# A change to a kernel

A Trainium2 kernel in raw Bass. Each change is traced through the code before it is run; then its result is given, and at the end why.

## The inputs

From the reference program:

~~~python
D_MODEL = 1024
BATCH = 1
SEQ = 512
DEPTH = 1
N_MEM = 256
EPS = 1e-6
D_FF = 2816
HG_HEADS = 4
HG_DK = 128
HG_DV = 128
HG_CHUNK = 64
HG_K = HG_HEADS * HG_DK
HG_V = HG_HEADS * HG_DV
HG_COLS = 2 * HG_K + 2 * HG_V
DIL_GROUPS = ((128, 1), (512, 4), (2048, 16))
DIL_HEADS = 4
DIL_DH = 128
DIL_W = DIL_HEADS * DIL_DH
DIL_COLS = len(DIL_GROUPS) * 3 * DIL_W
ALIBI_HEADS = len(DIL_GROUPS) * DIL_HEADS
MEM_HEADS = 4
MEM_DH = 128
MEM_W = MEM_HEADS * MEM_DH
N_BRANCH = 3
GATE_COLS = N_BRANCH * D_MODEL
SPLITS = (HG_K, 2 * HG_K, 2 * HG_K + HG_V, HG_COLS, HG_COLS + DIL_COLS, HG_COLS + DIL_COLS + MEM_W)
D_IN = HG_COLS + DIL_COLS + MEM_W + GATE_COLS
GRID_W = 64
CTX_LEN = 256
N_MOD = 6
D_HY = 512
HY_ORDER = 2
HY_BANDS = 16
HY_EMB = 1 + 2 * HY_BANDS
HY_FFN = 64
HY_DECAY_TARGET = 1e-2
HY_FAST_PCT = 0.3
HY_SLOW_PCT = 1.5
NA_HEADS = 8
HEAD_DIM = 64
D_NA = NA_HEADS * HEAD_DIM
WIN_ROWS = 8
WIN_COLS = 16
ROPE_THETA = 10000.0
NEG_INF = -1e30
PEER_HEADS = 8
def setup_inputs(seed=0):
    out = dict(first_inputs(seed))
    for name, value in second_inputs(seed + 1).items():
        if name != "x":
            out[name + "_2"] = value
    return out
def setup_inputs(seed=0):
    import zlib
    import numpy as np
    out = dict(_drawn_inputs(seed))
    spreads = {}
    factors = {'b_gate': 8.0,
     'hg_lb_logits': 15.286,
     'mem_norm_w': 4.099,
     'ctx_2': 2.671,
     'norm1_g_2': 6.239,
     'norm2_g_2': 27.408,
     'b_in_2': 5.068,
     'hy_conv_b_2': 6.41,
     'hy_f1_b_2': 8.0,
     'hy_f2_b_2': 6.565,
     'hy_f3_b_2': 5.721,
     'hy_sin_freq_2': 8.0,
     'q_norm_g_2': 60.191,
     'k_norm_g_2': 64.0,
     'na_rpb_2': 64.0,
     'hg_norm_w': 2.929,
     'peer_w_q_2': 2.71,
     'peer_u_2': 3.21,
     'peer_v_2': 2.69}
    for name, (base, spread) in spreads.items():
        noise = np.random.default_rng([zlib.crc32(name.encode()), seed]).standard_normal(out[name].shape)
        drawn = base * np.exp(spread * noise) if base else spread * noise
        out[name] = jnp.asarray(drawn.astype(out[name].dtype))
    for name, factor in factors.items():
        out[name] = (out[name] * factor).astype(out[name].dtype)
    return out
~~~

## The kernel

This version passes the check below. Parts that the changes do not touch are left out, as marked.

~~~python
from contextlib import ExitStack
import numpy as np
import concourse.bass as bass
from concourse import mybir
F32 = mybir.dt.float32
F32R = mybir.dt.float32r
U32 = mybir.dt.uint32
ALU = mybir.AluOpType
ACT = mybir.ActivationFunctionType
AX_X = mybir.AxisListType.X
P = 128
TOK = 512
TT = TOK // P
D = 1024
DC = D // P
EPS = 1e-6
FF = 2816
FC = FF // P
# ... lines 19 to 23 left out
FB = 8
# ... lines 25 to 27 left out
EXP_GROUPS = 16
# ... lines 29 to 31 left out
SHARED = EXP_GROUPS - AHEAD
# ... lines 33 to 46 left out
PARTS = [
# ... lines 48 to 72 left out
def attention_steps(kind):
    steps = []
# ... lines 75 to 84 left out
def gate_parts(kind):
    return 4 if kind == "na" else 2
class Stepper:
    def __init__(self):
        self.step = 0
        self.told = 0
        self.block = 0
# ... lines 92 to 124 left out
def late_at(u):
    count, units = len(late_operations()), UNIT * (EXP_GROUPS - 1)
# ... lines 127 to 141 left out
        self.engine, self.sem, self.n, self.turn = engine, sem, 0, 0
# ... lines 143 to 146 left out
def program(nc, a):
    with ExitStack() as ctx:
        cache = {}
        def sem(name):
            if name not in cache:
                cache[name] = ctx.enter_context(nc.semaphore(name))
            return cache[name]
# ... lines 154 to 196 left out
        FH = place("hidden_hi", [P, FC, TOK], F32R, A0)
        FL = place("hidden_lo", [P, FC, TOK], F32R, A0 + FC * 2048)
# ... lines 199 to 207 left out
        ROWS = {"f1": (UR, UT), "d1": (URD, UTD), "f2": (UR[:2], UT), "q": (URW, UTW)}
# ... lines 209 to 240 left out
        MG = place("merge_gates", [P, 2, 6, TOK], F32, A0)
# ... lines 242 to 252 left out
        F0 = A0 + FC * 4096
# ... lines 254 to 272 left out
        HZ = place("hy_z", [P, 2, TOK], F32, W1 + 16384)
        HCV = place("hy_conv", [P, 2, TOK], F32, W1 + 24576)
        HTM = place("hy_token_major", [P, 3, TT, TOK], F32, W1 + 28672)
        XF2 = place("operand_2", [P, DC, TOK], F32, W1)
        SH = place("signal_hi", [P, TT, TOK], F32R, W1)
        SL = place("signal_lo", [P, TT, TOK], F32R, W1 + 8192)
        HY = place("hy_out", [P, HYC, TOK], F32, W1 + 16384)
        SPH = place("spectrum_hi", [P, FB, TOK], F32R, x_at)
        SPL = place("spectrum_lo", [P, FB, TOK], F32R, x_at + 16384)
# ... lines 282 to 359 left out
        block = ctx.enter_context(nc.Block())
        @block.sync
        def _(sp):
# ... lines 363 to 376 left out
            def part(name, first=0, count=None):
                n0, src = START[name] + first, a["w_" + name]
                count = (dict(PARTS)[name] - first if count is None else count)
                done = 0
                if name in ("hg", "dil", "mq", "memkv", "gate1", "merge1", "wout1", "hyz", "naqkv"):
                    while done < count:
                        unit(src[first + done], n0 + done, (n0 + done) % RING)
                        copy_values()
                        done += 1
                if name == "hyk":
                    for u in DFT_UNITS:
                        unit(src[u], n0 + done, (n0 + done) % RING)
                        done += 1
                while count - done >= 8 and n0 + done < RING:
                    unit(src[first + done], n0 + done, (n0 + done) % RING)
                    done += 1
                turns = (count - done) // RING
                if turns > 1:
                    with sp.Fori(0, turns) as i:
                        for u in range(RING):
                            n = n0 + done + u
                            unit(src[first + done + u + RING * i], n + RING * i, n % RING)
                    done += turns * RING
                while done < count:
                    unit(src[first + done], n0 + done, (n0 + done) % RING)
                    done += 1
# ... lines 403 to 411 left out
            part("ffn1_gu", RING, 4 * FC - RING)
            for name, _ in PARTS[1:-3]:
                part(name)
            part("peer_ahead", 0, BY_TILE * TT + RING)
# ... lines 416 to 432 left out
            part("peer", RING)
            part("peer_out")
# ... lines 435 to 438 left out
        @block.gpsimd
        def _(pool):
# ... lines 441 to 455 left out
            def gather(k):
                which, s = sources[k]
                if k == 0:
                    pool.wait_ge(sem("values_copied"), 16 * 8 * EXP_GROUPS)
                    for part in TABLE:
                        into = len(ROWS[part][1])
                        for i in range(into):
                            pool.wait_ge(sem(f"table_stored_{part}{i}"), 64 * len(TABLE[part]) // into)
# ... lines 464 to 483 left out
                    gather(k)
            assert not after
        @block.tensor
        def _(pe):
# ... lines 488 to 494 stand in the diff
            def block_(kc, hi, lo, width=TOK, gate=False, in_loop=False, piece=None, ready=None,
                       bank=None, order=None):
                b = st.block % 4 if bank is None else bank
                for k in range(kc) if piece is None else piece:
                    if ready:
                        ready(k)
                    if st.step % UNIT == 0:
                        pe.wait_ge(sem("lo_ready"), st.units_(st.step // UNIT + 1))
                    if k == 0 and not in_loop:
                        claim(b)
                    slot, col = (st.step // UNIT) % RING, st.step % UNIT
                    if order:
                        col += order[k] - k
                    wh = HI[:, slot, col * P:(col + 1) * P]
                    wl = LO[:, slot, col * P:(col + 1) * P]
                    out = BANK[b][:, 0:width]
                    pe.matmul(out, wh, hi(k), start=(k == 0), stop=False)
                    pe.matmul(out, wh, lo(k), start=False, stop=False)
                    ins = pe.matmul(out, wl, hi(k), start=False, stop=(k == kc - 1))
                    st.step += 1
                    if st.step % UNIT == 0 or k == kc - 1:
                        ins.then_inc(sem("pe_steps"), st.step - st.told)
                        st.told = st.step
                if piece is not None and piece[-1] < kc - 1:
                    return
                if bank is None:
                    st.block += 1
                if gate:
                    n["gate"] += 1
                    owner[b] = ("gate_ready", n["gate"])
                elif not in_loop:
                    n["freed"] += 1
                    owner[b] = ("block_free", n["freed"])
            def x_ops():
                return (lambda k: XH[:, k, :]), (lambda k: XL[:, k, :])
# ... lines 530 to 534 left out
            def pieces_of(total):
                base = n.get("operand", 0)
                n["operand"] = base + total
                return lambda k: pe.wait_ge(sem("operand_ready"), base + k + 1)
            def sums(pieces, matrix, width, bank=4):
# ... lines 540 to 546 left out
                owner[bank] = ("sum_read", n["sum"])
            def sum_piece(c, bank=4):
# ... lines 549 to 554 left out
                if c == DC - 1:
                    n["sum"] += 1
                    owner[bank] = ("sum_read", n["sum"])
            def added_sums():
# ... lines 559 to 567 left out
                owner[4] = ("sum_read", n["sum"])
            def blocks_together(count, hi, lo, ready, in_loop=False):
                u0, b0 = st.step // UNIT, st.block
                if not in_loop:
                    for i in range(count):
                        claim((b0 + i) % 4)
                for k in range(DC):
                    ready(k)
                    for i in range(count):
# ... lines 577 to 588 left out
                st.step += UNIT * count
                st.told = st.step
                st.block += count
                if not in_loop:
                    for i in range(count):
                        n["freed"] += 1
                        owner[(b0 + i) % 4] = ("block_free", n["freed"])
            def two_blocks(kc, hi, lo, ready):
                u0, b0 = st.step // UNIT, st.block
                assert st.step % UNIT == 0 and kc == UNIT
                for i in range(2):
                    claim((b0 + i) % 4)
                for k in range(kc):
                    ready(k)
                    for i in range(2):
                        if k == 0:
                            pe.wait_ge(sem("lo_ready"), u0 + i + 1)
                        slot, out = (u0 + i) % RING, BANK[(b0 + i) % 4][:]
                        wh, wl = HI[:, slot, k * P:(k + 1) * P], LO[:, slot, k * P:(k + 1) * P]
                        pe.matmul(out, wh, hi(k), start=(k == 0), stop=False)
                        pe.matmul(out, wh, lo(k), start=False, stop=False)
                        ins = pe.matmul(out, wl, hi(k), start=False, stop=(k == kc - 1))
                        if k == kc - 1:
                            ins.then_inc(sem("pe_steps"), UNIT)
                st.step += UNIT * 2
                st.told = st.step
                st.block += 2
                for i in range(2):
                    n["freed"] += 1
                    owner[(b0 + i) % 4] = ("block_free", n["freed"])
            def sum_pair(matrix, bank):
# ... lines 620 to 626 left out
                owner[bank] = ("sum_read", n["sum"])
            def turn(sources):
# ... lines 629 to 635 left out
                owner[b] = ("turned", n["turn"])
            def filter_layer(layer):
# ... lines 638 to 645 left out
                owner[6] = ("layer_read", layer + 1)
            def ffn(name):
                ready = pieces_of(DC)
                hi, lo = x_ops()
# ... lines 650 to 652 left out
                ada = name == "ffn1"
                per = 8 if ada else 4
                def two_pairs(i):
                    first = isinstance(i, int) and i == 0
                    for u in range(4):
                        if u % 2 == 0:
                            wait(pe, sem("block_free"), freed + 4 * i + u - 2)
                        if first and not ada and u < 3:
                            if u == 0:
                                blocks_together(3, hi, lo, ready, in_loop=True)
                        else:
                            block_(DC, hi, lo, in_loop=True, ready=ready if first and u == 0 else None)
# ... lines 665 to 674 left out
                turns = FC // 2
                with pe.Fori(2, turns) as i:
                    st.units = per * (i - 2)
                    two_pairs(i)
                st.units = 0
# ... lines 680 to 693 stand in the diff
                        n["square"] += 1
                        pe.wait_ge(sem("square_used"), n["square"])
                        sums(DC, ONES, NMEM, bank=5)
                    if name == "ffn2" and m in LAYER_AFTER:
                        filter_layer(LAYER_AFTER.index(m))
                n["square"] += DC - (2 if name == "ffn2" else 1)
                added_sums()
            def gate_block(part=0, parts=1):
                size = DC // parts
                block_(DC, *x_ops(), gate=True, bank=n["beside"] % 2,
# ... lines 704 to 709 stand in the diff
                for j in range(2):
                    k = 2 * u + j
                    w = slice(j * TOK, j * TOK + TOK)
                    pe.matmul(BANK[5][0:4, :], CP[:, k, :], HI[:, slot, w], start=(k == 0), stop=False)
                    ins = pe.matmul(BANK[5][0:4, :], CP[:, k, :], LO[:, slot, w], start=False, stop=(k == DC - 1))
                ins.then_inc(sem("pe_steps"), UNIT)
                st.step += UNIT
                st.told = st.step
            def ada_fold(g):
                pe.wait_ge(sem("ada_rows_ready"), g + 1)
                if not isinstance(g, int) or g:
                    pe.wait_ge(sem("ada_added"), g)
                for m in range(4):
                    ins = pe.matmul(BANK[6][:, 2 * m:2 * m + 2], AR[0:4, m * P:(m + 1) * P],
                                    VEC[0:4, VCOL["fold"]:VCOL["fold"] + 2], start=True, stop=True)
# ... lines 725 to 732 stand in the diff
                        if kind == "dil":
                            lhs, rhs = DZ[:, g, q0:q0 + P], DZ[:, 3 + g, k0:k1]
                        elif kind == "mem":
                            lhs, rhs = MQ[:, h, q0:q0 + P], MKV[:, h, k0:k1]
                        else:
                            r0, c = 64 * (h % 2), h // 2
                            lhs = NZ[r0:r0 + 64, c, q0:q0 + P]
                            rhs = NZ[r0:r0 + 64, 4 + c, :] if g == 0 else CK[r0:r0 + 64, c, :]
                        pe.matmul(BANK[b][:, 0:k1 - k0], lhs, rhs, start=True, stop=True)\
                            .then_inc(sem("score_ready"), 1)
                        n["piece"] += 1
                        owner[b] = ("score_read", n["piece"])
                def values(step, h, t, ranges):
                    probs = (NS if kind == "na" else DS)[:, n["prob"] % 2]
# ... lines 747 to 749 left out
                    for g, (k0, k1) in enumerate(ranges):
                        for k in range(k0, k1, P):
                            if kind == "dil":
                                v = DV[:, g, k // P, :]
                            elif kind == "mem":
# ... lines 755 to 763 left out
                    r0, rows = (64 * (h % 2), 64) if kind == "na" else (0, P)
                    groups = [keys[i:i + 4] for i in range(0, len(keys), 4)]
                    base_ = n["turn"]
                    turn([probs[:, c:c + P] for c, _ in groups[0]])
                    for i, group in enumerate(groups):
# ... lines 769 to 775 stand in the diff
                                            (NP if kind == "na" else DP)[:, n["ag"] % 2, j * P:(j + 1) * P],
                                            start=(i == 0 and j == 0),
                                            stop=(i == len(groups) - 1 and j == len(group) - 1))
                        ins.then_inc(sem("group_used"), 1)
                        n["ag"] += 1
                    n["ov"] += 1
# ... lines 782 to 788 stand in the diff
                values(len(steps) - 1, *before)
            operand(1)
            ffn("ffn1")
            owner[5] = ("ada_rows_ready", 12)
            owner[6] = ("ada_added", 12)
            rest = (lambda k: TH[:, k, :]), (lambda k: TL[:, k, :])
            blocks_together(3, *rest, pieces_of(DC))
            for m in range(3, 8):
                block_(DC, *rest)
            operand(DC)
            inputs = n["freed"] + 4
            for m in range(8, 16):
                block_(DC, *x_ops())
                if m == 13:
                    pe.wait_ge(sem("block_free"), inputs)
                for h in {13: (0, 1), 14: (2, 3)}.get(m, ()):
                    turn([ZI[:, h, t * P:(t + 1) * P] for t in range(TT)])
            for _ in range(6):
                gate_block()
# ... lines 808 to 810 left out
            for h in range(HEADS):
# ... lines 812 to 819 left out
                if h % 2:
                    ins.then_inc(sem("hg_scores_done"), 1)
                    owner[b] = ("hg_scores_read", h // 2 + 1)
            pe.wait_ge(sem("turned"), n["turn"])
            for c in range(NCH - 1):
# ... lines 825 to 830 left out
                owner[b] = ("state_ready", c + 1)
                gate_block(c % 4, 4)
            gate_block(3, 4)
            pe.wait_ge(sem("hg_scores_read"), 2)
            pe.wait_ge(sem("state_ready"), NCH - 1)
            for h in range(HEADS):
# ... lines 837 to 845 left out
                owner[b] = ("hg_out_read", h + 1)
            for h in range(HEADS):
                for m in range(9):
                    block_(DC, *x_ops())
                    if h == 0 and m < HEADS:
                        sums(1, ONES, TOK)
                pe.wait_ge(sem("block_free"), n["freed"])
                for g in range(3):
                    turn([DZ[:, 6 + g, t * P:(t + 1) * P] for t in range(TT)])
                attend("dil", h, h + 1)
            operand(4 + 4)
            for m in range(4):
                block_(DC, *x_ops())
                if m == 0:
                    sums(DC, ONES, NMEM)
            ready = pieces_of(DC)
            for m in range(8):
                block_(DC, lambda k: MH[:, k, :], lambda k: ML[:, k, :], width=NMEM,
                       ready=ready if m == 0 else None)
            pe.wait_ge(sem("block_free"), n["freed"])
            for h in range(HEADS):
                turn([MKV[:, 4 + h, t * P:(t + 1) * P] for t in range(2)])
            attend("mem")
            operand(4)
            branches_ready.append(n["operand"])
            for m in range(DC // 2):
# ... lines 872 to 880 stand in the diff
            operand(DC)
            def filter_tile(o, i):
                b = 5 + n["small"] % 2
                t, d = i // 2, i % 2
                claim(b)
# ... lines 886 to 888 left out
                n["small"] += 1
                owner[b] = ("filter_read", n["small"])
            def filter_norm(o, i):
# ... lines 892 to 897 left out
                owner[bank] = ("norm_read", o + 1)
            pe.wait_ge(sem("sin_ready"), 3)
            for m in range(8):
                block_(DC, lambda k: CXH[:, k, :], lambda k: CXL[:, k, :], width=NMEM)
# ... lines 902 to 917 left out
            for o in range(2):
                ready = pieces_of(2 * TT)
                for m in DFT_ORDER:
                    e0 = 4 if m < 5 else 0
                    block_(TT, lambda k: EOH[:, e0 + (EVEN_ORDER[k] if e0 else k), :],
                           lambda k: EOL[:, e0 + (EVEN_ORDER[k] if e0 else k), :],
                           ready=(lambda k: ready(e0 + k)) if m in (0, 5) else None,
                           order=EVEN_ORDER if e0 else None)
                    for what, i in after.get((o, m), ()):
# ... lines 927 to 931 left out
                            sum_pair(PAIR, 6)
                        elif what == "turn":
                            if i == 0:
                                pe.wait_ge(sem("block_free"), freed_context)
                            turn([CVF[:, c, i * P:(i + 1) * P] for c in range(4)])
# ... lines 937 to 953 stand in the diff
                    block_(FB, *spectrum)
            ready = pieces_of(DC)
            for m in range(12):
                block_(DC, *x_ops(), ready=ready if m == 0 else None)
                if m == 0:
# ... lines 959 to 961 left out
            for c in range(8):
                sums(1, PAIR, TOK)
                gate_block()
# ... lines 965 to 967 left out
                owner[5] = ("swap_read", c + 1)
            for t in range(TT):
                turn([NZ[:, 8 + c, t * P:(t + 1) * P] for c in range(4)])
            pe.wait_ge(sem("na_ready"), 1)
            attend("na")
            operand(4 + 4)
            branches_ready.append(n["operand"])
# ... lines 975 to 983 stand in the diff
            for m in range(16):
                block_(DC, *x_ops(), ready=ready if m == 0 else None)
            pe.wait_ge(sem("keys_loaded"), 16)
            pe.wait_ge(sem("block_free"), n["freed"])
            for t in range(TT):
                for q in range(4):
                    b = 5 + n["piece"] % 2
# ... lines 991 to 995 left out
                    n["piece"] += 1
                    owner[b] = ("score_read", n["piece"])
                for k in range(BY_TILE):
                    block_(DC, *dense_ops(), width=ND, gate=True)
# ... lines 1000 to 1006 left out
            pe.wait_ge(sem("turned"), n["turn"])
            for b in (5, 6):
                claim(b)
            for q in range(QUARTERS):
# ... lines 1011 to 1018 left out
                while k < end:
                    stop = min(end, k // DC * DC + DC)
                    block_(DC, *dense_ops(), width=ND, gate=True, piece=range(k % DC, k % DC + stop - k))
                    k = stop
            for b in (5, 6):
                owner[b] = ("stage_ready", QUARTERS)
            for b in range(4):
                claim(b)
            freed, b0 = n["freed"], st.block
            def group(g):
                for m in range(8):
                    if m < 4:
                        pe.wait_ge(sem("block_free"), freed + 8 * g + m - 3)
                    else:
                        pe.wait_ge(sem("expert_ready"), 8 * g + m - 3)
                    block_(DC, *dense_ops(), width=ND, in_loop=True)
                for m in range(8):
                    if m == 0:
                        pe.wait_ge(sem("expert_ready"), 8 * g + 5)
                    elif m >= 2:
                        pe.wait_ge(sem("block_free"), freed + 8 * g + m - 1)
                    block_(8, lambda k: WH[:, k, :], lambda k: WL[:, k, :], width=ND, in_loop=True,
                           ready=(lambda k: pe.wait_ge(sem("expert_ready"), 8 * g + k + 1)) if m == 0 else None,
# ... lines 1042 to 1047 left out
            def out_group(shift, j, last=False):
                for m in range(8):
                    pe.wait_ge(sem("block_free"), freed + 8 * SHARED + 8 * (shift + j) + m - 1)
                    block_(8, *outputs(j), width=ND, in_loop=True,
                           ready=(lambda k: pe.wait_ge(sem("expert_ready"), 8 * SHARED + 8 * (shift + j) + k + 1))
# ... lines 1053 to 1066 left out
        @block.scalar
        def _(act):
            n = {"unit": 0, "square": 0, "sum": 0, "turn": 0, "ag": 0, "ov": 0, "f": 0, "gate": 0,
                 "exp": 0, "freed": 0, "h": 0, "beside": 0, "load": 0, "open": 0}
# ... lines 1071 to 1082 left out
            def units(count):
                for _ in range(count):
# ... lines 1085 to 1087 left out
            def stored():
                for s in range(2):
                    wait(act, sem(f"gate_stored{s}"), 16 * ((n["beside"] + 1 - s) // 2))
            def gate_block(bias, dst, stage=None):
                s = n["beside"] % 2
                units(1)
                if stage is None:
                    wait(act, sem("square_used"), n["square"])
                act.wait_ge(sem("pe_steps"), UNIT * n["unit"])
                wait(act, sem(f"gate_stored{s}"), 16 * (n["beside"] // 2))
                src = (SQ if stage is None else stage)[:, s, :]
                act.activation(src, BANK[s][:], ACT.Identity, bias=bias).then_inc(sem("gate_ready"), 1)
                n["gate"] += 1
                n["beside"] += 1
                act.wait_ge(sem("gate_ready"), n["gate"])
                act.dma_start(dst, src).then_inc(sem(f"gate_stored{s}"), 16)
            def gate1():
                k = n["beside"]
                m, i, br = k // 6, k % 6 // 3, k % 3
                gate_block(vec("b_gate", br * DC + 2 * m + i), G1[k])
            def gate2(stage=None):
                k = n["beside"] - 3 * DC
                m, br = k // 2, k % 2
                gate_block(vec("b_in2", 24 + br * DC + m), G2[k], stage)
            def load_gates(source, count, first, freed):
                s = n["load"] % 2
                n["load"] += 1
                act.wait_ge(sem("block_free"), freed)
                act.dma_start(MG[:, s, 0:count, :], source[first:first + count].rearrange("g p t -> p g t"))\
                    .then_inc(sem(f"gates_back{s}"), 16)
            def open_gates(count):
# ... lines 1119 to 1121 left out
                for i in range(2):
                    part = MG[:, s, i * count // 2:(i + 1) * count // 2, :].rearrange("p g t -> p (g t)")
                    act.activation(part, part, ACT.Sigmoid).then_inc(sem("gates_open"), 1)
# ... lines 1125 to 1150 left out
            def highs(hi, src, count, shift=None, first=0):
                for c in range(first, first + count):
# ... lines 1153 to 1161 left out
            def highs_after(hi, src, count, name, first, each=0):
                for c in range(count):
# ... lines 1164 to 1173 left out
                act.activation(dst, src, ACT.Copy).then_inc(sem("turned"), 1)
# ... lines 1175 to 1198 left out
            def ffn(name, freed0, beside=None):
                n0 = n["unit"]
                which = "f1" if name == "ffn1" else "f2"
                mix = 2 if name == "ffn1" else 1
                silu0 = 0 if name == "ffn1" else FC
                def two_pairs(i):
                    for u in range(4 * mix):
                        split(n0 + 3 + u, 4 * mix * i)
                        if beside and i == 0 and u == 0:
                            beside()
# ... lines 1209 to 1226 left out
                for i in range(FC // 2):
                    two_pairs(i)
                assert saves[which] == len(TABLE[which])
                n["unit"] += 2 * FC * mix
                n["freed"] = freed0 + 2 * FC
                n0_block[0] += 2 * FC
                if name == "ffn1":
                    units(4)
                    act.wait_ge(sem("pe_steps"), UNIT * 4 * FC)
                    for _ in URD:
                        load_rows("d1")
                else:
# ... lines 1239 to 1242 left out
                    act.wait_ge(sem("hidden_ready"), 2 * FC)
# ... lines 1244 to 1246 left out
                for m in range(DC):
                    units(units_by(m) - issued)
                    issued = max(issued, units_by(m))
                    if name == "ffn1":
# ... lines 1251 to 1253 left out
                    square(YT[:, m, :], TOK, "block_free", n["freed"] + m + 1)
# ... lines 1255 to 1267 left out
            def blocks(count, kc=DC):
                units(count * kc // UNIT)
                n0_block[0] += count
                n["freed"] += count
            def blocks_and_squares(src, table=False):
                for m in range(DC):
                    blocks(1)
                    squares_from.setdefault("wout2" if table else "wout1", []).append(n["square"])
                    square(src[:, m, :], TOK, "block_free", n["freed"])
# ... lines 1277 to 1285 left out
            def attend(kind, h0=0, h1=99):
                steps = [s for s in attention_steps(kind) if h0 <= s[0] < h1]
                S = NS if kind == "na" else DS
                T = NP if kind == "na" else DP
# ... lines 1290 to 1295 left out
                def transposed(h, t, ranges):
                    left = sum(k1 - k0 for k0, k1 in ranges) // P
                    while left:
                        k = min(4, left)
                        left -= k
                        wait(act, sem("group_used"), n["ag"] - 1)
                        turned(T[:, n["ag"] % 2, 0:k * P])
                        n["ag"] += 1
                def out(h, t, ranges):
# ... lines 1305 to 1309 left out
                    if kind == "na":
                        r0 = 64 * (h % 2)
                        dst, src = NO[r0:r0 + 64, h // 2, t * P:(t + 1) * P], BANK[b][r0:r0 + 64, 0:P]
                    else:
                        dst, src = (DO if kind == "dil" else MO)[:, h, t * P:(t + 1) * P], BANK[b][:, 0:P]
                    act.activation(dst, src, ACT.Copy).then_inc(sem("out_read"), 1)
                exps(*steps[0])
                for i, s in enumerate(steps):
                    if kind == "na" and s[1] == 1 and s[0] + 1 < NAH:
                        bias(s[0] + 1)
                    transposed(*s)
                    if i + 1 < len(steps):
                        exps(*steps[i + 1])
                    if i % gate_parts(kind) == gate_parts(kind) - 1:
                        gate2() if kind == "na" else gate1()
# ... lines 1325 to 1344 left out
            ffn("ffn1", n["freed"], x_squares)
# ... lines 1346 to 1359 left out
            act.wait_ge(sem("block_free"), n["freed"] - 1)
# ... lines 1361 to 1383 left out
            act.wait_ge(sem("block_free"), n["freed"])
# ... lines 1385 to 1391 left out
            stored()
# ... lines 1393 to 1397 left out
            for h in range(HEADS):
# ... lines 1399 to 1406 left out
                attend("dil", h, h + 1)
            highs_after(YH[1], DO, 4, "out_read", n["ov"])
            act.wait_ge(sem("group_used"), out_groups[0])
            act.dma_start(MT[:], a["mem"]).then_inc(sem("mem_loaded"), 16)
            stored()
# ... lines 1412 to 1419 left out
            attend("mem")
            highs_after(YH[2], MO, 4, "out_read", n["ov"])
            stored()
# ... lines 1423 to 1446 left out
            def transforms(count):
                units(count)
# ... lines 1449 to 1467 left out
            for c in range(2):
                square(CK[:, c, :], NMEM, "block_free", kept + c + 1)
# ... lines 1470 to 1474 left out
            for c in range(2, 4):
                square(CK[:, c, :], NMEM, "block_free", kept + c + 1)
# ... lines 1477 to 1498 left out
            for c in range(13):
# ... lines 1500 to 1503 left out
                if c == TT:
                    highs_after(SH, HTM[:, 0], TT, "turned", n["turn"])
            for o in range(2):
# ... lines 1507 to 1510 left out
                for t in range(TT):
                    blocks(1, FB)
                    if o == 0:
                        act.wait_ge(sem("block_free"), n["freed"])
                        act.activation(SH[:, t, :], HTM[:, 0, t, :], ACT.Copy).then_inc(sem("piece_high"), 1)
# ... lines 1516 to 1523 left out
            blocks(12)
            square(NZ[:, 0, :], TOK, "block_free", n["freed"] - 12 + 1)
            for c in range(8):
                root(TOK, 64, table=c == 0)
# ... lines 1528 to 1536 stand in the diff
            act.wait_ge(sem("operand_ready"), branches_ready[1])
            load_gates(G2, 4, 0, n["freed"])
            for m in range(DC // 2):
                if m + 1 < DC // 2:
# ... lines 1541 to 1561 left out
            def ahead_gelu(j, steps, shift=0):
                s = j % 2
                act.wait_ge(sem("pe_steps"), steps)
# ... lines 1565 to 1567 left out
                act.wait_ge(sem("gate_ready"), n["gate"] + j + 1 + shift)
# ... lines 1569 to 1582 left out
            act.wait_ge(sem("turned"), n["turn"])
# ... lines 1584 to 1595 left out
            def hot_units(until):
                while done["units"] < until:
                    v = done["units"]
                    units(1)
                    ahead_gelu(BY_TILE * TT + v, UNIT * n["unit"])
                    done["units"] += 1
            done = {"units": 0}
# ... lines 1603 to 1665 left out
        @block.vector
        def _(dve):
            st = Stepper()
            n = {"freed": 0, "sum": 0, "high": 0, "piece": 0, "exp": 0, "product": 0,
                 "gate": 0, "groups": [], "operand": 1, "made": 0}
            link = Link(dve, sem("dve_order"))
            dve.memset(TINY[:], EPS).then_inc(sem("epsilon_set"), 1)
            def done(kc):
                st.step += kc
                dve.wait_ge(sem("pe_steps"), st.steps_(st.step))
                b = st.block % 4
                st.block += 1
                return BANK[b]
            def free(ins, count=1):
                n["freed"] += count
                ins.then_inc(sem("block_free"), count)
            def evacuated():
                dve.wait_ge(sem("block_free"), n["freed"])
            def copy_blocks(dst, count, kc=DC, width=TOK, bias=None, first=0, scaled=False):
                for m in range(first, first + count):
                    bank = done(kc)
# ... lines 1687 to 1716 left out
            def lows(lo, src, hi, count, shift=None, first=0):
                for c in range(first, first + count):
# ... lines 1719 to 1726 left out
            def normed(dst, src, hi, lo, width, gain, shift=None, by=None, beside=None):
                by = RSTD[:, 0:width] if by is None else by
                for c in range(DC + 2):
# ... lines 1730 to 1734 left out
                    if beside:
                        beside(c)
                dve.wait_ge(sem("operand_ready"), n["operand"])
            def post(src, name, factor, beside=None):
                for c in range(DC):
# ... lines 1740 to 1743 left out
                    if beside:
                        beside(c)
# ... lines 1746 to 1748 left out
            def turn_rows(which, k, uses=None):
                loaded, stored = ROWS[which]
                i, o = k % len(loaded), k % len(stored)
                by = (lambda buffers: k // len(buffers)) if uses is None else uses
                dve.wait_ge(sem(f"rows_loaded_{which}{i}"), 16 * by(loaded) + 16)
                wait(dve, sem(f"table_stored_{which}{o}"), 64 * by(stored))
                turned_rows(stored[o], loaded[i]).then_inc(sem(f"rows_turned_{which}"), 1)
# ... lines 1756 to 1771 left out
            def ffn(k):
                s0, b0, freed0 = st.step, st.block, n["freed"]
# ... lines 1774 to 1778 left out
                def two_pairs(i):
                    table = not isinstance(i, int) or 0 < i < FC // 2 - 1
                    if isinstance(i, int) and i == FC // 2 - 1:
                        for o, buffer in enumerate(UT):
                            dve.wait_ge(sem(f"table_stored_{which}{o}"), 64 * len(TABLE[which]) // 2)
                    for p in range(2):
# ... lines 1785 to 1791 left out
                        dve.wait_ge(sem("silu_ready"), FC * k + 2 * i + p + 1)
                        dve.tensor_tensor(SG[:, p, :], SG[:, p, :], BANK[(b0 + 2 * p + 1) % 4][:], ALU.mult)\
                            .then_inc(sem("block_free"), 2)
                        dve.wait_ge(sem("block_free"), freed0 + 4 * i + 2 * p + 2)
                        dve.tensor_copy(FH[:, 2 * i + p, :], SG[:, p, :]).then_inc(sem("hidden_high"), 1)
                        dve.wait_ge(sem("hidden_high"), FC * k + 2 * i + p + 1)
                        dve.tensor_tensor(FL[:, 2 * i + p, :], SG[:, p, :], FH[:, 2 * i + p, :].bitcast(F32),
                                          ALU.subtract).then_inc(sem("hidden_ready"), 1)
# ... lines 1800 to 1807 left out
                with dve.Fori(2, FC // 2 - 1) as i:
                    two_pairs(i)
                two_pairs(FC // 2 - 1)
# ... lines 1811 to 1840 left out
            def ada_rows(steps):
                dve.wait_ge(sem("pe_steps"), steps)
# ... lines 1843 to 1850 left out
            def attend(kind, h0=0, h1=99):
                steps = [s for s in attention_steps(kind) if h0 <= s[0] < h1]
                S = NS if kind == "na" else DS
                scale = 0.125 if kind == "na" else P ** -0.5
                def scores(h, t, ranges):
                    e = n["exp"] % 2
                    if n["exp"] >= 2:
                        dve.wait_ge(sem("group_used"), n["groups"][n["exp"] - 2])
                    col = 0
                    for g, (k0, k1) in enumerate(ranges):
                        bank = SCB[n["piece"] % 2]
                        n["piece"] += 1
                        dve.wait_ge(sem("score_ready"), n["piece"])
                        w = k1 - k0
                        dst = S[:, e, col:col + w]
                        if kind == "dil":
                            x0 = k0 + (TOK - P) - P * t
                            ins = dve.scalar_tensor_tensor(dst, bank[:, 0:w], scale, DB[:, g, x0:x0 + w],
                                                           ALU.mult, ALU.add)
                        elif kind == "na" and g == 0:
                            ins = dve.scalar_tensor_tensor(dst, bank[:, 0:w], scale,
                                                           NB[:, h % 2, 64 * (6 - 2 * t):64 * (14 - 2 * t)],
                                                           ALU.mult, ALU.add)
                        else:
                            ins = dve.tensor_scalar(dst, bank[:, 0:w], scale, None, ALU.mult)
                        ins.then_inc(sem("score_read"), 1)
                        col += w
                    before = n["groups"][-1] if n["groups"] else 0
                    n["groups"].append(before - (-(col // P) // 4))
                    n["exp"] += 1
                    dve.wait_ge(sem("score_read"), n["piece"])
                    dve.tensor_reduce(NMX[:, e:e + 1], S[:, e, 0:col], AX_X, ALU.max, negate=True)\
                        .then_inc(sem("max_ready"), 1)
# ... lines 1884 to 1891 left out
                for s in steps:
                    if kind == "na" and s[1] == 0:
# ... lines 1894 to 1898 left out
                    scores(*s)
# ... lines 1900 to 1923 left out
            def residual_low(lo, name, hi):
                def beside(c):
                    for d in ([c - 1] if c else []) + ([c] if c == DC - 1 else []):
                        scaled_low(lo[:, d, :], HT[:, d, :], vec(name, d), hi[:, d, :])
                return beside
# ... lines 1929 to 1936 left out
            normed(XFM, HT, XH, XL, TOK, lambda c: vec("mix_pre", c), beside=first_blocks)
# ... lines 1938 to 1972 left out
            dve.wait_ge(sem("turned"), HEADS)
# ... lines 1974 to 1997 left out
                        ins.then_inc(sem("dve_order"), 1)
                ins.then_inc(sem("state_ready"), 1)
                dve.wait_ge(sem("state_ready"), c + 1)
                dve.wait_ge(sem("dve_order"), link.n)
# ... lines 2002 to 2010 left out
            for h in range(HEADS):
                copy_blocks(DZ, 9)
                dve.wait_ge(sem("bias_loaded"), 16 * (h + 1))
                attend("dil", h, h + 1)
# ... lines 2015 to 2020 left out
            attend("mem")
            st.skip(8, 0)
            lows(YL[2], MO, YH[2], 4)
            def merge(dst, gates):
                dve.wait_ge(sem("piece_made"), n["made"])
                for i, gate in enumerate(gates):
                    free(dve.tensor_tensor(MP[:, i, :], gate, done(4)[:], ALU.mult))
# ... lines 2028 to 2046 left out
            def context_block(c):
                bank = done(DC)
# ... lines 2049 to 2082 left out
            def transformed(o, m):
                free(dve.tensor_tensor(KHAT[:, o, m, :], done(TT)[:], (MS if o else RSTD)[:], ALU.mult))
# ... lines 2085 to 2137 left out
            turns0 = 4 + 4 + 12 + sum(-(-(sum(k1 - k0 for k0, k1 in r) // P) // 4)
                                      for kind in ("dil", "mem") for _, _, r in attention_steps(kind)) + 4 + 2
            for c in range(12):
                bank = done(DC)
                free(dve.tensor_scalar(HZ[:, c % 2, :], bank[:], vec("b_in2", c), None, ALU.add))
                evacuated()
                if c >= 2:
                    dve.wait_ge(sem("turned"), turns0 + c - 1)
                z, out = HZ[:, c % 2, :], HCV[:, c % 2, :]
# ... lines 2147 to 2150 left out
                                         ALU.mult, ALU.add).then_inc(sem("conv_ready"), 1)
                if c == TT + 1:
                    lows(SL, HTM[:, 0], SH, TT)
            for o in range(2):
                for i in range(4):
                    ar, ai = done(TT), done(TT)
                    kr, ki = KHAT[:, o, i, :], KHAT[:, o, 5 + i, :]
                    kr2 = KHAT[:, o, 4, :] if i == 0 else kr
                    t0, t1 = HCV[:, 0, :], HCV[:, 1, :]
                    re, im = BANK[5], BANK[6]
                    link(dve.tensor_tensor(t0, ar[:], kr, ALU.mult))
                    link(dve.tensor_tensor(re[:], ai[:], ki, ALU.mult))
                    made(dve.tensor_tensor(re[:], t0, re[:], ALU.subtract))
                    link(dve.tensor_tensor(t1, ai[:], kr2, ALU.mult))
                    free(dve.tensor_tensor(im[:], ar[:], ki, ALU.mult), 2)
                    evacuated()
                    made(dve.tensor_tensor(im[:], t1, im[:], ALU.add))
# ... lines 2168 to 2170 left out
                dve.wait_ge(sem("turned"), turns0 + 12)
                for t in range(TT):
                    bank = done(FB)
                    free(dve.tensor_tensor(HTM[:, 0, t, :], bank[:], HTM[:, 1 + o, t, :], ALU.mult))
                    if o == 0:
                        low(SL[:, t, :], HTM[:, 0, t, :], SH[:, t, :])
# ... lines 2177 to 2201 left out
            attend("na")
# ... lines 2203 to 2211 left out
            for m in range(DC):
                for k in turns_at("wout2", m):
                    turn_rows("q", k)
                bank = done(DC)
# ... lines 2216 to 2234 left out
                    ins.then_inc(sem("dve_order"), 1)
                dve.wait_ge(sem("dve_order"), link.n)
            for t in range(TT):
                for q in range(4):
                    bank = SCB[n["piece"] % 2]
                    n["piece"] += 1
                    dve.wait_ge(sem("score_ready"), n["piece"])
                    dve.tensor_copy(PS[:, 4 * q:4 * q + 4, :].rearrange("p a b -> p (a b)"), bank[:])\
                        .then_inc(sem("score_read"), 1)
                dve.wait_ge(sem("score_read"), n["piece"])
# ... lines 2245 to 2272 left out
                    dve.wait_ge(sem("turned"), turns1 + t - 1)
# ... lines 2274 to 2291 left out
            dve.wait_ge(sem("turned"), turns1 + TT - 1)
# ... lines 2293 to 2330 left out
            s0, b0, freed0 = st.step, st.block, n["freed"]
# ... lines 2332 to 2353 left out
            def add(v, c):
# ... lines 2355 to 2357 left out
                ins.then_inc(sem("block_free"), 1)
# ... lines 2359 to 2408 left out
            for c in range(8):
# ... lines 2410 to 2416 left out
                dve.wait_ge(sem("block_free"), freed0 + 8 * (EXP_GROUPS - 1) + c + 1)
# ... lines 2418 to 2427 left out
def weight_blocks(w, column0=0, count=None):
# ... lines 2429 to 2431 left out
    first = column0 // P
    return w[first:] if count is None else w[first:first + count]
# ... lines 2434 to 2444 left out
    for g, (window, dil) in enumerate(((128, 1), (512, 4), (2048, 16))):
# ... lines 2446 to 2490 left out
def lay_out(v):
# ... lines 2492 to 2539 left out
    hy, na = weight_blocks(one("w_hy_out_2")), weight_blocks(one("w_na_out_2"))
# ... lines 2541 to 2574 left out
~~~

## The check

Each version is built for the chip and then run in the instruction-level simulator with its race detector on. The run must end, and the outputs must be finite and agree with the reference within bounds. A version can fail by a data race, a semaphore race, a deadlock, NaN or inf, wrong values, a read of memory that it has not written, or a refusal by the build. The simulator fills memory that was never written with NaN and refuses most reads of bytes that still belong to an earlier tile.

## Change 1, to the kernel above

~~~diff
--- before.py
+++ after.py
@@ -488,7 +488,7 @@
             st = Stepper()
             owner = {}
             n = {"square": 0, "sum": 0, "turn": 0, "piece": 0, "prob": 0, "ov": 0, "gate": 0,
-                 "freed": 0, "ag": 0, "small": 0, "beside": 0}
+                 "freed": 0, "ag": 0, "small": 0, "beside": 0, "gate_piece": 0}
             def claim(b):
                 if b in owner:
                     wait(pe, sem(owner[b][0]), owner[b][1])
@@ -680,14 +680,15 @@
                 st.skip(per * (turns - 3), 4 * (turns - 3))
                 n["freed"] += 2 * FC
                 for b in range(4):
-                    owner[(st.block - 4 + b) % 4] = ("block_free", n["freed"])
+                    owner[(st.block - 4 + b) % 4] = ("block_free", n["freed"] - (2 if b < 2 else 0))
                 if ada:
                     ada_fold(turns - 1)
                     for u in range(4):
                         ada_unit(u)
-                pe.wait_ge(sem("hidden_ready"), FC * (1 if name == "ffn1" else 2))
+                hidden0 = 0 if name == "ffn1" else FC
                 for m in range(DC):
-                    block_(FC, lambda k: FH[:, k, :], lambda k: FL[:, k, :])
+                    block_(FC, lambda k: FH[:, k, :], lambda k: FL[:, k, :],
+                           ready=(lambda k: pe.wait_ge(sem("hidden_ready"), hidden0 + k + 1)) if m == 0 else None)
                     if ada and m == 0:
                         ada_fold(turns)
                     if name == "ffn2" and m == 1:
@@ -704,6 +705,15 @@
                        piece=range(part * size, part * size + size))
                 if part == parts - 1:
                     n["beside"] += 1
+            def gate_pieces(count):
+                while count:
+                    done = n["gate_piece"]
+                    part = min(count, DC - done)
+                    block_(DC, *x_ops(), gate=True, bank=n["beside"] % 2, piece=range(done, done + part))
+                    n["gate_piece"] = (done + part) % DC
+                    if n["gate_piece"] == 0:
+                        n["beside"] += 1
+                    count -= part
             def ada_unit(u):
                 pe.wait_ge(sem("lo_ready"), st.units_(st.step // UNIT + 1))
                 slot = (st.step // UNIT) % RING
@@ -725,8 +735,16 @@
                 ins.then_inc(sem("ada_folded"), 1)
             def attend(kind, h0=0, h1=None):
                 steps = [s for s in attention_steps(kind) if h0 <= s[0] < (h1 or 99)]
-                def scores(h, t, ranges):
+                def beside(step):
+                    if kind == "na":
+                        return 2
+                    if step == len(steps) - 1:
+                        return 2 if kind == "mem" else 3
+                    return 3 if kind == "dil" and step == len(steps) - 2 else 4
+                def scores(h, t, ranges, first=False):
                     for g, (k0, k1) in enumerate(ranges):
+                        if first and g == 2:
+                            gate_pieces(2)
                         b = 5 + n["piece"] % 2
                         claim(b)
                         q0 = P * t
@@ -769,7 +787,7 @@
                         if i + 1 < len(groups):
                             turn([probs[:, c:c + P] for c, _ in groups[i + 1]])
                         if i == 0:
-                            gate_block(step % gate_parts(kind), gate_parts(kind))
+                            gate_pieces(beside(step))
                         pe.wait_ge(sem("turned"), base_ + i + 1)
                         for j, (_, v) in enumerate(group):
                             ins = pe.matmul(BANK[b][r0:r0 + rows, 0:P], v,
@@ -782,7 +800,9 @@
                     owner[b] = ("out_read", n["ov"])
                 before = None
                 for i, s in enumerate(steps):
-                    scores(*s)
+                    scores(*s, i == 0)
+                    if kind == "mem" and i == 1:
+                        gate_pieces(2)
                     if before:
                         values(i - 1, *before)
                     before = s
@@ -872,9 +892,9 @@
                 for _ in range(2):
                     for br in range(3):
                         block_(4, lambda k: YH[br][:, k, :], lambda k: YL[br][:, k, :])
-            ready = pieces_of(DC)
-            for m in range(DC):
-                block_(DC, *x_ops(), ready=ready if m == 0 else None)
+            two_blocks(DC, *x_ops(), pieces_of(DC))
+            for m in range(2, DC):
+                block_(DC, *x_ops())
             n["square"] += DC - 1
             added_sums()
             ffn("ffn2")
@@ -937,17 +957,24 @@
                         else:
                             sum_piece(i, bank=5)
                             sum_piece(i + 1, bank=5)
+            def forward_block(m, ready):
+                block_(TT, lambda k: SH[:, k, :], lambda k: SL[:, k, :], ready=ready if m == 0 else None)
             ready = pieces_of(DC)
             for c in range(13):
                 if c < 12:
                     block_(DC, *x_ops(), ready=ready if c == 0 else None)
+                else:
+                    signal = pieces_of(TT)
+                    for m in range(2):
+                        forward_block(m, signal)
                 if c:
                     pe.wait_ge(sem("conv_ready"), c)
                     turn([HCV[:, (c - 1) % 2, t * P:(t + 1) * P] for t in range(TT)])
             for o in range(2):
-                ready = pieces_of(TT)
-                for m in range(FB):
-                    block_(TT, lambda k: SH[:, k, :], lambda k: SL[:, k, :], ready=ready if m == 0 else None)
+                if o:
+                    signal = pieces_of(TT)
+                for m in range(0 if o else 2, FB):
+                    forward_block(m, signal)
                 spectrum = (lambda k: SPH[:, k, :]), (lambda k: SPL[:, k, :])
                 two_blocks(FB, *spectrum, pieces_of(FB))
                 for m in range(2, TT):
@@ -975,9 +1002,9 @@
             for m in range(DC):
                 for br in range(2):
                     block_(4, lambda k: Y2H[br][:, k, :], lambda k: Y2L[br][:, k, :])
-            ready = pieces_of(DC)
-            for m in range(DC):
-                block_(DC, *x_ops(), ready=ready if m == 0 else None)
+            two_blocks(DC, *x_ops(), pieces_of(DC))
+            for m in range(2, DC):
+                block_(DC, *x_ops())
             n["square"] += DC - 1
             added_sums()
             ready = pieces_of(DC)
@@ -1528,9 +1555,9 @@
                 if c < 7:
                     square(NZ[:, c + 1, :], TOK, "block_free", n["freed"] - 12 + c + 2)
                 gate2(GST)
-            stored()
             for t in range(TT):
                 turned(NV[:, t, :])
+            stored()
             attend("na")
             highs_after(Y2H[1], NO, 4, "out_read", n["ov"])
             stored()
~~~

### Trace

1. The hunks in order.
 - PE counter `gate_piece` is added.
 - FFN end: `owner` thresholds of the four rotating banks; the single `hidden_ready` wait becomes a wait per chunk in down block 0.
 - `gate_pieces` is added: banks 0/1, the weight ring, `gate_ready`.
 - `attend`: `beside` counts, a piece before group 2 of the first scores, one after mem step 1, and `gate_pieces(beside(step))` for the half or quarter gate.
 - First output projection: `two_blocks` for m = 0, 1.
 - Filter section: `forward_block`; the first two forward blocks move ahead of the last `turn` of `HCV`.
 - Second output projection: `two_blocks` again.
 - ACT: `stored()` moves behind the four `turned(NV...)`.

2. FFN bank owners. DVE frees per pair with `.then_inc(sem("block_free"), 2)`, pair p holding banks `(b0 + 2 * p)` and `(b0 + 2 * p + 1)`. There are 44 blocks, so `st.block - 4` is the first block of the last trip. Pair 0 frees at `n["freed"] - 2`, pair 1 at `n["freed"]`. The instruction carrying the increment reads bank 2p+1 and follows `silu_ready`, so bank 2p has been read too. Down block 0 then writes b0 while DVE reads b0+3: different banks, which the Trainium skill's PSUM page allows.

3. `hidden_ready` per chunk. DVE increments once per chunk in the order 2i+p, with FL after FH by `hidden_high`. So value hidden0+k+1 means chunk k is complete. For ffn2, hidden0 = 22; k = 0 waits for 23, k = 21 for 44. Blocks m ≥ 1 follow block 0 on PE, so they are covered. DVE's hidden work needs gate/up blocks already issued, so no cycle arises.

4. Do the gate totals agree?
 - dil, 4 steps a head: 2 before group 2, then 4, 4, 3, 3 = 16 = 2 gates.
 - mem, 16 steps: 2 after step 1's scores, then 15 × 4 + 2, = 64 = 8 gates.
 - na, 32 × 2 = 64; it shows no third range.
 ACT's calls stay at every second step (fourth for na): 2 a head, 8, 8. `gate_piece` returns to 0 each time.

5. Gate deadlock, dil head. After values(0), 6 pieces; after values(1), 10, so gate 0 is finished and gate 1 opened. ACT calls the first `gate1()` after `transposed(1)` and `exps(2)`. If this step has three key groups, the third `turn` follows those pieces, and gate 1's unit must be split before that call. ACT's `split(n0 + 3 + u, ...)` shows a lead of three units in the FFN, and `blocks_together(3, ...)` in PE agrees with it; `units` itself is left out (1085 to 1087). Bank 1's old owner is a block whose `block_free` PE has awaited before attending. In mem, gate m+1 needs `gate_ready` of gate m-1, issued at ACT step 2m-1, before step 2m's turns are copied. No cycle is visible.

6. `two_blocks` for the projections. Steps before: 24 × 4 = 96 per... for the first merge, each trip adds 6 blocks of 4 steps, 24 steps, over 4 trips = 96; for the second 16 × 4 = 64. Both are multiples of 8, so `assert st.step % UNIT == 0` holds. Both banks are claimed first; their owners are merge blocks, which DVE frees without needing the projection. Each block posts UNIT at k = 7, block 0 first, so DVE's `done(DC)` order is kept. Unit u0+1 falls inside the lead of three.

7. Forward blocks, operand and weights. `signal = pieces_of(TT)` is taken after `pieces_of(DC)`, as before, so operand numbers match. Two blocks of 4 steps use one unit, and weight order does not change. The signal comes from `lows(SL, HTM[:, 0], SH, TT)` at DVE's `c == TT + 1`, that is c = 5, long before c = 12. The banks are those of z blocks 8 and 9, freed before DVE waits for later turns. So nothing hangs here.

8. The same move, seen from the readers of `HCV`. At c = 12, PE now issues forward block 0, forward block 1, then `pe.wait_ge(sem("conv_ready"), c)` and `turn([HCV[:, (c - 1) % 2, ...`. (12 - 1) % 2 = 1, so that turn reads `HCV[:, 1, :]`. Turn c = 11 reads `HCV[:, 0, :]` and stands before both forward blocks.

9. Who writes `HCV[:, 1]` next? DVE, for o = 0, i = 0: `ar, ai = done(TT), done(TT)`, then `t0, t1 = HCV[:, 0, :], HCV[:, 1, :]`, a write of t0, two operations into bank 5, and `link(dve.tensor_tensor(t1, ai[:], kr2, ALU.mult))`. The two `done` calls wait on `pe_steps` for the 8 steps of forward blocks 0 and 1. Formerly those blocks followed the last turn on PE, and the Trainium skill states that matmuls complete in program order, so `pe_steps` implied the turn had read. Now the count is met before the turn starts.

10. Is there another edge? In the z loop, DVE at c = 11 waits `turned >= turns0 + 10`, covering conv 0 to 9 only. PE's in-order completion of turn c = 11 covers conv 10 and thus t0. For conv 11, the first wait on `turned` is `dve.wait_ge(sem("turned"), turns0 + 12)`, which stands after the i loop, before `HTM`. `conv_ready` = 12 orders DVE's earlier write before PE's read, not PE's read before the later write. Between the `done` calls and t1 stand only `link` and `made`; `made` has its body left out, but it takes DVE's own result, as `dve.wait_ge(sem("piece_made"), n["made"])` shows. `free` and `evacuated` come after t1. So PE's transpose reading `HCV[:, 1]` and DVE's t1 write are unordered: a write-after-read race in SBUF.

11. Does timing hide it? DVE runs about three 512-column operations between `done` and t1, while the transposes may be quicker once their bank is claimed. Values may thus come out right, but no semaphore enforces an order.

12. ACT's moved `stored()`. The gate copies from `GST` may still be in flight while `turned(NV...)` writes `NV`. The placement of `NV` and `GST` is left out, so nothing can be concluded. `stored()` still precedes `attend("na")`.

13. Weighing: gate counts, bank owners, hidden chunks and paired blocks all close. The reordered forward blocks remove the only ordering between the last transpose's read of `HCV[:, 1, :]` and DVE's reuse of it as t1. The race detector is forecast to report that first, on every schedule; the remaining chance of passing rests on an unseen wait inside `made`.

Verdict before the run: it fails with a data race (chance of passing: 8 in 100).

### Result

The version failed with a data race.

~~~text
RaceCondition: Single-core race (core 0)
WRITE(hy_conv_166) without proper synchronization with prior op READ(hy_conv_166) which is PE instruction #7406, but this WRITE is only synchronized with PE instructions through #7405.
Prior Instruction I-10056 :  PE Matmult wait:S[turned]>=84 out=[dt.float32@bank7_set:[[512, 128], [1, 128]]] in=[dt.float32@identity_57_set:[[128, 128], [1, 128]], dt.float32@hy_conv_166_set+512:[[1024, 128], [1, 128]]] start_tensor_calc=True stop_tensor_calc=True is_transpose=True tile_size=(128, 128) tile_position=(0, 0) 
Current Instruction I-25934 : DVE TensorTensor out=[dt.float32@hy_conv_166_set+512:[[1024, 128], [1, 512]]] in=[dt.float32@bank3_set:[[512, 128], [1, 512]], dt.float32@filter_dft_146_set+2048:[[9216, 128], [1, 512]]] op=AluOpType.mult  update:S[dve_order]++1
~~~

## Trying a fix

Steps 8 to 10 found it: PE instruction #7406 reads `HCV[:, 1]` (offset +512) for turn 12, while DVE I-25934 writes t1 there, synchronized only through #7405. DVE needs turn 12's completion before its first t1 write; waiting there keeps the early forward blocks.

~~~diff
--- before.py
+++ after.py
@@ -2189,4 +2189,6 @@
                     link(dve.tensor_tensor(re[:], ai[:], ki, ALU.mult))
                     made(dve.tensor_tensor(re[:], t0, re[:], ALU.subtract))
+                    if o == 0 and i == 0:
+                        dve.wait_ge(sem("turned"), turns0 + 12)
                     link(dve.tensor_tensor(t1, ai[:], kr2, ALU.mult))
                     free(dve.tensor_tensor(im[:], ar[:], ki, ALU.mult), 2)
~~~

The count `turns0 + 12` covers the last of the 12 turns, so every transpose has read `HCV[:, 1]` before t1 is written. PE issues that turn without needing t1, and ACT's copy of it likely needs nothing DVE makes later, so a deadlock is unlikely. The main risk is a fault hidden behind this one, chiefly ACT's moved `stored()` if `NV` shares bytes with `GST`. Chance of passing: 82 in 100.

The patched version passed the check.

The run confirms that the added wait ends the reported race and that the build runs through without deadlock in the simulator; the patched version was not run on a chip. It cures the fault and keeps both early forward blocks. The wait holds the first t1 write, and DVE's work after it, until ACT's copy of the last turn as well as PE's read. By the printed order, issuing `forward_block(1)` after that turn would also mend it, undoing half the move; that was not run.

## Why change 1 failed

The deciding rule, from the code and message: a semaphore value covers its incrementing instruction and what completes before it, nothing issued later. In the kernel before the change every forward block followed the last turn. With the in-order completion named in step 9, the same `pe_steps` wait proved the read finished.

A chip is exposed too: no wait holds DVE's t1 write until that read is done, and the skill's overview calls unsynced access to the same memory a real hazard. Wrong values there: not run.

The trace in hindsight. The forecast before the run was right, and steps 8 to 10 decided it. Step 5 rested on left-out lines for the three key groups and the three-unit lead, step 10 on the unseen body of `made`, and step 12 stayed open.

The pass settles the doubts of steps 5 and 12 for the simulator, because the patched version keeps these hunks; no run tested either of them alone. The message settles step 10's: a wait for that turn inside `made` would have ordered the write of t1 after the read.

To carry over. When work is moved ahead of a read on the same engine, such as matmul blocks ahead of a transpose on PE, check every consumer that waits on the moved work's semaphore and then overwrites what the read takes. Such an overwrite needs another wait that covers the read. In-order completion covers only what was issued before the increment.
